# A change to a kernel

A Trainium2 kernel in Tile. Each change is traced through the code before it is run; then its result is given, and at the end why.

## The inputs

From the reference program:

~~~python
D_MODEL = 1024
BATCH = 1
SEQ = 256
DEPTH = 1
HEAD_DIM = 64
NSA_HEADS = D_MODEL // (2 * HEAD_DIM)
NSA_KV_GROUPS = max(1, NSA_HEADS // 4)
NSA_HPG = NSA_HEADS // NSA_KV_GROUPS
NSA_CMP_LEN = 32
NSA_CMP_STRIDE = 16
NSA_CMP_HID = 128
NSA_SEL_BLOCK = 64
NSA_SEL_TOP = 16
NSA_WINDOW = 512
NSA_Q_CHUNK = 64
MOBA_HEADS = D_MODEL // (2 * HEAD_DIM)
MOBA_BLOCK = 256
MOBA_TOP = 3
MOBA_Q_CHUNK = 32
N_EXPERTS = 32
TOP_K = 4
D_FF = 1024
SWIGLU_LIMIT = 7.0
SWIGLU_ALPHA = 1.702
MOE_BLOCK = 128
EPS = 1e-6
NEG = -1e30
FORCE_SCORE = 1e4
NSA_W = NSA_HEADS * HEAD_DIM
NSA_KV_W = NSA_KV_GROUPS * HEAD_DIM
MOBA_W = MOBA_HEADS * HEAD_DIM
MIX_W = NSA_W + MOBA_W
IN_WIDTHS = (NSA_W, NSA_KV_W, NSA_KV_W, NSA_KV_W, NSA_KV_W, NSA_KV_W, NSA_KV_W,
             3 * NSA_HEADS, MOBA_W, MOBA_W, MOBA_W)
IN_W = sum(IN_WIDTHS)
_gather_blocks = jax.vmap(jax.vmap(lambda blocks, idx: blocks[idx]))
DEPTH_2 = 2
N_META = 16
N_MIXERS = 2
SB_HEADS = 16
Q_BLOCK = 128
LRU_BLOCKS = 8
def setup_inputs(seed=0):
    out = dict(first_inputs(seed))
    for name, value in second_inputs(seed + 1).items():
        if name != "x":
            out[name + "_2"] = value
    return out
def setup_inputs(seed=0):
    import zlib
    import numpy as np
    out = dict(_drawn_inputs(seed))
    spreads = {}
    factors = {'ada_b': 2.932,
     'ln1_g': 8.0,
     'ln2_g': 4.435,
     'nsa_q_gain': 8.0,
     'nsa_k_gain': 8.0,
     'nsa_cmp_pos': 3.545,
     'moba_q_gain': 8.0,
     'moba_k_gain': 8.0,
     'router_b': 3.46,
     'exp_b1': 8.0,
     'exp_b2': 42.502,
     'norm_mix_2': 3.074,
     'lru_conv_b_2': 49.584,
     'lru_b_rg_2': 200.0,
     'lru_b_ig_2': 163.539,
     'norm_final_2': 23.533,
     'norm_mlp_2': 6.531}
    for name, (base, spread) in spreads.items():
        noise = np.random.default_rng([zlib.crc32(name.encode()), seed]).standard_normal(out[name].shape)
        drawn = base * np.exp(spread * noise) if base else spread * noise
        out[name] = jnp.asarray(drawn.astype(out[name].dtype))
    for name, factor in factors.items():
        out[name] = (out[name] * factor).astype(out[name].dtype)
    return out
~~~

## The kernel

This version passes the check below. Parts that the changes do not touch are left out, as marked.

~~~python
from contextlib import ExitStack
import numpy as np
import concourse.bass as bass
from concourse import mybir
F32 = mybir.dt.float32
F32R = mybir.dt.float32r
BF16 = mybir.dt.bfloat16
I32 = mybir.dt.int32
U32 = mybir.dt.uint32
AF = mybir.ActivationFunctionType
ALU = mybir.AluOpType
AX = mybir.AxisListType
# ... lines 13 to 16 left out
S = 256
META = 16
NT = META + S
N_EXP = 32
N_WIDE = 2
# ... lines 22 to 42 left out
    mm = np.zeros((128, 16))
# ... lines 44 to 101 left out
class Stream:
    def __init__(self, nc, raw, spl, depth, ahead, cut):
        self.nc, self.raw, self.spl = nc, raw, spl
        self.items, self.units, self.raws = [], [], []
        self.left, self.tiles, self.done = [], {}, {}
        self.base = self.n_load = self.n_split = self.n_get = self.n_raw = 0
        self.ahead, self.cut = ahead, cut
        self.limit = self.hold = None
        self.bufs = [(lambda: raw.tile([128, 2048], F32, name="wraw", tag="wraw"), None, -1)] * depth
    def widen(self, places, until):
        self.bufs = [(p, until, -1) for p in places] + self.bufs
        self.pump()
    def add(self, parts, units):
        i = len(self.items)
        self.left.append(len(units))
        if units == ["raw"]:
            self.raws.append(i)
        else:
            self.units += [(i, u) for u in units]
        self.items.append(parts)
# ... lines 122 to 167 left out
    def get_raw(self):
        i = self.raws[self.n_raw]
        self.n_raw += 1
        def used():
            self.left[i] = 0
            del self.tiles[i]
            self.pump()
        return self.tiles[i], used
def _v(pattern, **kw):
    return lambda t: t.rearrange(pattern, **kw)
# ... lines 178 to 189 left out
class Ker:
    def __init__(self, ctx, tc, A, coff, tap=None):
        self.ctx, self.tc, self.nc, self.A = ctx, tc, tc.nc, A
# ... lines 193 to 195 left out
    def pool(self, name, bufs=1, space=None, ctx=None):
        kw = {"space": space} if space is not None else {}
        return (ctx or self.ctx).enter_context(self.tc.tile_pool(name=name, bufs=bufs, **kw))
    def fill(self, n=1):
        for _ in range(n):
            if self.bg:
                self.bg.pop(0)()
    def at(self, n, f):
# ... lines 204 to 218 left out
        self.nc.scalar.copy(out=hi, in_=x)
        self.nc.vector.tensor_tensor(out=lo, in0=x, in1=hi.bitcast(F32), op=ALU.subtract)
    def mm3(self, o, wh, wl, xh, xl, first, last):
        mm = self.nc.tensor.matmul
        mm(o, lhsT=wh, rhs=xh, start=first, stop=False)
        mm(o, lhsT=wh, rhs=xl, start=False, stop=False)
        mm(o, lhsT=wl, rhs=xh, start=False, stop=last)
# ... lines 226 to 245 left out
        return self.arena.tile(shape, dt, name=name, tag="ar_" + tag)
    def widen(self, tags, until):
        self.st.widen([lambda t=t: self.ar(t, [128, 2048], F32, "wraw_" + t) for t in tags], until)
    def widen_split(self, until):
        st = self.st
        st.widen([lambda: st.spl.tile([128, 2048], F32, name="wraw_s", tag="wsp") for _ in range(5)], until)
    def setup(self):
        nc, A = self.nc, self.A
# ... lines 254 to 260 left out
        def c(name):
            o, n = self.koff[name]
            return self.cst[:, o:o + n]
# ... lines 264 to 273 left out
    def queue_pre(self):
        A, st = self.A, self.st
# ... lines 276 to 317 left out
        for c in range(2):
            cs = slice(c * 512, c * 512 + 512)
# ... lines 320 to 326 left out
    def ada(self, s, pool, tag):
        nc = self.nc
        st = {}
        def bank(name):
            return pool.tile([128, 512], F32, name=name, tag=tag, bufs=1)
        def part(q):
            def go():
                t, used = self.st.get_raw()
                if q == 0:
                    st["ps"] = bank("adap")
                ps = st["ps"][:, 0:256]
                for i in range(2):
                    c = self.cond[:, 2 * q + i:2 * q + i + 1].to_broadcast([128, 32])
                    for j in range(4):
                        o = i * 1024 + j * 256
                        nc.tensor.matmul(ps[32 * j:32 * j + 32], lhsT=c, rhs=t[:, o:o + 256], start=(q == i == 0),
                                         stop=(q == 3 and i == 1))
                used()
                if q == 3:
                    nc.vector.tensor_copy(out=self.acc[:, s % 2], in_=ps)
# ... lines 347 to 357 left out
        st = self.st
        for _ in range(n):
# ... lines 360 to 364 left out
        ps = self.ps_d.tile([128, 512], F32, name="dps", tag="dps")
# ... lines 366 to 374 left out
    def dense_v(self, xh, xl, evac):
        mm = self.nc.tensor.matmul
        ps = [self.ps_d.tile([128, 512], F32, name="dps", tag="dps") for _ in range(2)]
        for u in range(2):
            wh, wl = (x.rearrange("p (k m) -> p k m", k=4) for x in self.st.get())
            for k4 in range(4):
                k = 4 * u + k4
                for c in range(2):
                    cs = slice(c * 128, c * 128 + 128)
# ... lines 384 to 391 left out
    def pre(self):
        nc, A, tc = self.nc, self.A, self.tc
        h = self.h
        X = slice(META, NT)
        ident = self.c("ident")
        with ExitStack() as ctx:
# ... lines 398 to 431 left out
            s1, s0 = self.ada(1, pa, "tp"), self.ada(0, self.ps_m, "ot")
# ... lines 433 to 467 left out
    def mixer(self, H, L):
# ... lines 469 to 475 left out
        ident = self.c("ident")
        nop = lambda: None
# ... lines 478 to 501 left out
        def hid_part(i):
            def go():
                w1, used = self.st.get_raw()
                w1 = w1.rearrange("p (l h) -> p l h", l=16)
                ps = self.ps_m.tile([128, 512], F32, name="hid", tag="m")
                for l in range(16):
                    j = l % 4
                    nc.tensor.matmul(ps[32 * j:32 * j + 32, 0:128], lhsT=kc[i][:, l], rhs=w1[:, l], start=(l < 4),
                                     stop=(l >= 12))
                used()
                x = state["hid", i] = self.vvt[:, 256 + 128 * i:384 + 128 * i]
                nc.vector.tensor_copy(out=x, in_=ps[:, 0:128])
            return go
        def hid_turn(i):
            def go():
                ps = self.ps_m.tile([128, 512], F32, name="hid", tag="m")
                nc.tensor.matmul(ps[:, 0:32], lhsT=state["hid", i], rhs=sel, start=True, stop=True)
                hidden(i, ps)
# ... lines 520 to 540 left out
        kr = pp.tile([128, 4, 32], F32, name="kr")
# ... lines 542 to 565 left out
        def ev_norm(group, i, n):
            def evac(m, ps):
# ... lines 568 to 573 left out
                sg = state[group]
# ... lines 575 to 582 left out
        def scaled(group, i, gain):
            def go():
                t = zs[group][:, i]
                ps = self.ps_m.tile([128, 512], F32, name="hb", tag="m")
                nc.tensor.matmul(ps[:, 0:S], lhsT=self.spread[:, 2 * i:2 * i + 2].rearrange("p a b -> p (a b)"),
                                 rhs=state[group, "r"][:, 0], start=True, stop=True)
                nc.vector.scalar_tensor_tensor(out=t, in0=t, scalar=gain, in1=ps[:, 0:S], op0=ALU.mult, op1=ALU.mult)
# ... lines 590 to 628 left out
        cs = ptt[:, 1792:2048].rearrange("p (a b) -> p a b", a=16)
# ... lines 630 to 658 left out
        def attend(n, t, q, k, v, heads, g, first, last):
# ... lines 660 to 694 left out
            def turn():
                for a in range(2):
                    tp = (self.ps_m if a else pa).tile([128, 512], F32, name="tp", tag="m" if a else "tp")
                    for b in range(3):
                        nc.tensor.transpose(tp[:, b * 128:b * 128 + 128], p[:, a, b * 128:b * 128 + 128], ident)
                    if a:
                        nc.vector.tensor_copy(out=pt[:, a], in_=tp[:, 0:384])
                    else:
                        nc.scalar.copy(out=pt[:, a], in_=tp[:, 0:384])
# ... lines 704 to 716 left out
            return scores, soft, turn, values
        ats = []
        for t in range(4):
            hd2 = (t, t + 4)
            ats.append(attend(2 * t, t, qn[:, t], ksel, lambda a, b: vsw[:, b, 64 * a:64 * a + 64], hd2, gate(1, t), "c", False))
            ats.append(attend(2 * t + 1, t, qn[:, t], kwin, lambda a, b: vsw[:, b, 128 + 64 * a:192 + 64 * a], hd2, gate(2, t),
                              None, True))
        for t in range(4):
            ats.append(attend(8 + t, 4 + t, qm[:, t], kmo[:, t],
# ... lines 726 to 728 left out
        for i in range(n + 2):
            if i == 8:
                n_nsa = len(steps)
            if i >= 2:
                steps.append(ats[i - 2][2])
            if i < n:
                steps.append(ats[i][0])
# ... lines 736 to 740 left out
            steps.append(end)
        self.bg = [cvals, cscores, nop, csoft, nop, cturn] + steps[:n_nsa]
# ... lines 743 to 748 left out
        self.bg = [nop]
# ... lines 750 to 753 left out
        for i in range(2):
            self.dense_v(H, L, lambda c, ps, i=i: nc.scalar.copy(out=vm[:, c, i * 256:i * 256 + 256], in_=ps))
        while state.get("done", -1) < 3:
            self.fill()
        g1 = self.mod[:, 16:24]
        def w_out_half(t0, after):
            for u in range(4):
                wh, wl = (x.rearrange("p (k m) -> p k m", k=4) for x in self.st.get())
                for j in range(2):
                    m = 2 * u + j
                    ms = slice(j * 128, j * 128 + 128)
                    ps = self.ps_d.tile([128, 512], F32, name="dps", tag="dps")
                    for k in range(4):
# ... lines 767 to 770 left out
                        if k % 2:
                            self.fill()
# ... lines 773 to 777 left out
        self.fill(len(self.bg))
        self.side_to(0)
        self.b1a = self.ar("s6", [64, 2048], F32, "b1a")
        for j in range(2):
            nc.sync.dma_start(out=self.b1a[32 * j:32 * j + 32], in_=self.A["exp_b1"][0])
        self.b1 = self.ar("b1", [128, 2048], F32R, "b1")
        self.route_early()
        self.widen(("r0", "r1", "r2", "r3"), self.post_first)
        w_out_half(4, self.route_tile)
    def route_early(self):
        nc, A, pp, oc = self.nc, self.A, self.pp, self.oc
        ident = self.c("ident")
# ... lines 790 to 795 left out
        nc.vector.tensor_tensor(out=self.rwa, in0=rw, in1=a2.unsqueeze(2).to_broadcast([128, 8, 32]), op=ALU.mult)
# ... lines 797 to 802 left out
        self.before, self.onesb = cast("before", BF16, pp), cast("ones", BF16, pp)
# ... lines 804 to 810 left out
    def route_bias(self):
# ... lines 812 to 815 left out
        nc.vector.tensor_tensor(out=t, in0=rw, in1=self.mod[:, 24:32].unsqueeze(2).to_broadcast([128, 8, 32]), op=ALU.mult)
        u = self.xn[:, 0, 256:288]
        nc.vector.tensor_reduce(out=u, in_=t.rearrange("p k e -> p e k"), axis=AX.X, op=ALU.add)
        nc.vector.scalar_tensor_tensor(out=u[0:32], in0=self.c("ident")[0:32, 0:32], scalar=self.V("rb")[0:32], in1=u[0:32],
# ... lines 820 to 826 left out
    def route_tile(self, m):
# ... lines 828 to 837 left out
        def products():
            for c in range(2):
                ts = slice(c * 128, c * 128 + 128)
                nc.tensor.matmul(self.lt[:, 32 * c:32 * c + 32], lhsT=x[:, ts], rhs=self.rwa[:, m], start=(m == c == 0),
                                 stop=(m == 7 and c == 1))
            for c in range(2):
                nc.tensor.transpose(self.nat[c][m // 4][:, m % 4 * 128:m % 4 * 128 + 128], x[:, c * 128:c * 128 + 128],
                                    self.c("ident"))
            if m in (3, 6, 7):
                o, n = {3: (0, 512), 6: (0, 384), 7: (384, 128)}[m]
                for c in range(2):
                    nc.scalar.activation(out=self.xn[:, c, 512:512 + n], in_=self.nat[c][m // 4][:, o:o + n], func=AF.Square, scale=2.0 ** -5,
                                         accum_out=self.ms[:, c, m // 3:m // 3 + 1] if m < 7 else self.ms[:, c, 0:1])
        self.later(products, m == 7)
        if m == 4:
# ... lines 853 to 859 stand in the diff
        nc, A, tc, pp, oc = self.nc, self.A, self.tc, self.pp, self.oc
# ... lines 861 to 867 stand in the diff
        iota = self.c("iota")
        rn = self.rn = self.cp.tile([128, 3, 2], F32, name="rn")
        ms = pp.tile([128, 2], F32, name="mst")
        nc.vector.tensor_reduce(out=ms, in_=self.ms[:, :, 0:3], axis=AX.X, op=ALU.add)
        self.rsqrt(rn[:, 0], ms, rn[:, 1], rn[:, 2])
# ... lines 873 to 880 left out
        def rows(q, c, e):
            o = slice(q * 512, q * 512 + 512)
            r, hi, lo, x = rn[:, 0, c:c + 1], self.h2h[:, c, o], self.h2l[:, c, o], self.nat[c][q]
            if e is nc.scalar:
                e.activation(out=hi, in_=x, func=AF.Copy, scale=r)
            elif e is nc.vector:
                e.scalar_tensor_tensor(out=lo, in0=x, scalar=r, in1=hi.bitcast(F32), op0=ALU.mult, op1=ALU.subtract)
            else:
                nc.scalar.activation(out=xn[:, c, o], in_=x, func=AF.Copy, scale=r)
# ... lines 890 to 915 left out
        slot = self.slotp = pp.tile([128, 2, 32], F32, name="slot")
# ... lines 917 to 920 left out
        self.xs = {}
        pick, self.early = self.gather(0)
        pick()
        rows(0, 1, nc.vector)
        for _ in range(3):
            self.early.pop(0)()
        kr = pp.tile([32, 32], F32, name="keyr")
        kc = pp.tile([32, 4], F32, name="keyc")
        nc.vector.scalar_tensor_tensor(out=kr, in0=rk[0:32, 64:96], scalar=-64.0, in1=oc("keyrow")[0:32], op0=ALU.mult,
# ... lines 930 to 932 left out
        nc.vector.tensor_scalar(out=kr, in0=kr, scalar1=kc[:, 0:1], scalar2=None, op0=ALU.is_gt)
        nc.vector.tensor_reduce(out=kc[:, 1:2], in_=kr, axis=AX.X, op=ALU.add)
        P = self.P = mp.tile([32, 32], F32, name="P")
        nc.vector.tensor_scalar(out=P, in0=iota[0:32, 0:32], scalar1=kc[:, 1:2], scalar2=None, op0=ALU.is_equal)
        ids = self.ps_d.tile([128, 512], F32, name="ids", tag="dps")
        mm(ids[0:1, 0:32], lhsT=self.c("pcol")[0:32, 0:1], rhs=P, start=True, stop=True)
# ... lines 939 to 941 left out
        for c in range(2):
            nc.tensor.transpose(tp[0:32, c * 128:c * 128 + 128], slot[:, c], ident)
        sT = self.sT = self.k1[0:32]
        nc.vector.tensor_copy(out=sT[:, 0:256], in_=tp[0:32, 0:256])
        ps = self.ps_d.tile([128, 512], F32, name="slp", tag="dps")
        for c in range(2):
            mm(ps[:, c * 32:c * 32 + 32], lhsT=sT[:, c * 128:c * 128 + 128], rhs=P, start=True, stop=True)
# ... lines 949 to 955 left out
            nc.scalar.activation(out=self.g4[:, c], in_=mx[:, c, 0:4], func=AF.Exp, bias=sm[:, c:c + 1],
                                 accum_out=sm[:, 2 + c:3 + c])
        nc.vector.tensor_tensor(out=eq, in0=iota[:, 0:32].unsqueeze(1).to_broadcast([128, 8, 32]),
                                in1=ixf.rearrange("p c j -> p (c j)").unsqueeze(2).to_broadcast([128, 8, 32]), op=ALU.is_equal)
        self.P2 = mp.tile([128, 32], F32R, name="P2")
# ... lines 961 to 971 stand in the diff
        nc = self.nc
        r = pool.tile([128, 2], F32, name="gr")
        nc.vector.reciprocal(out=r, in_=self.sm[:, 2:4])
        g = pool.tile([128, 2, 4], F32, name="gn")
        nc.vector.tensor_tensor(out=g, in0=self.g4, in1=r.unsqueeze(2).to_broadcast([128, 2, 4]), op=ALU.mult)
        eg = pool.tile([128, 8, 32], F32, name="geq")
        nc.vector.tensor_tensor(out=eg, in0=self.eq, in1=g.rearrange("p c j -> p (c j)").unsqueeze(2).to_broadcast([128, 8, 32]),
# ... lines 979 to 983 left out
    def gates_t(self, G, ps):
        for c in range(2):
            self.nc.tensor.transpose(ps[0:32, c * 128:c * 128 + 128], G[:, c], self.c("ident"))
        return ps[0:32, 0:256]
    def gate_steps(self):
        nc, mp = self.nc, self.arena
        self.GT = mp.tile([32, S], F32, name="GT")
        self.SG = mp.tile([128, 512], F32R, name="SG")
        sg0 = self.ar("sg", [32, 512], F32, "sg0")
        gates = []
        def by_token():
            gates.append(self.gates(self.ep))
        def by_expert():
            g = self.gates_t(gates[0], self.pm.tile([128, 512], F32, name="gtt", tag="m"))
            nc.vector.tensor_copy(out=self.sT[:, 256:512], in_=g)
            nc.scalar.copy(out=self.GT, in_=g)
        def by_place():
            tq = self.pm.tile([128, 512], F32, name="slp", tag="m")
            nc.tensor.matmul(tq[0:32], lhsT=self.P, rhs=self.sT, start=True, stop=True)
            nc.gpsimd.tensor_copy(out=self.SG[64:128], in_=self.c("negsel")[64:128, 0:1].to_broadcast([64, 512]))
            nc.scalar.copy(out=self.SG[0:32], in_=tq[0:32])
            nc.vector.tensor_tensor(out=sg0, in0=tq[0:32], in1=self.SG[0:32].bitcast(F32), op=ALU.subtract)
            nc.scalar.copy(out=self.SG[32:64], in_=sg0)
        def bias2(m):
            def go():
                pb = self.pm.tile([128, 512], F32, name="pb", tag="m")
                nc.tensor.matmul(pb[:, 0:S], lhsT=self.b2[:, m * 128:m * 128 + 128], rhs=self.GT, start=True, stop=True)
                nc.vector.scalar_tensor_tensor(out=self.h[:, m, META:NT], in0=pb[:, 0:S], scalar=self.mod[:, 40 + m:41 + m],
# ... lines 1012 to 1018 stand in the diff
            ov = self.ov = mp.tile([32, S], F32, name="ov")
            nc.vector.tensor_scalar(out=ov, in0=self.sT[:, 0:256], scalar1=kc[:, 0:1], scalar2=None, op0=ALU.is_ge)
            nc.vector.tensor_reduce(out=kc[:, 1:2], in_=ov, axis=AX.X, op=ALU.add)
            self.nov = mp.tile([1, 1], I32, name="nov")
            self.over = kc
        def count():
            po = self.pm.tile([128, 512], F32, name="nov", tag="m")
            nc.tensor.matmul(po[0:1, 0:1], lhsT=self.over[:, 1:2], rhs=self.one[0:32], start=True, stop=True)
            nc.vector.tensor_copy(out=self.nov, in_=po[0:1, 0:1])
        nop = lambda: None
        return [nop, by_token, nop, by_expert, nop, by_place, beyond, nop, count], [bias2(m) for m in range(8)]
    def overflow(self):
        nc, A, tc = self.nc, self.A, self.tc
        h = self.h
        X = slice(META, NT)
        n = nc.values_load(self.nov[0:1, 0:1], min_val=0, max_val=1024, skip_runtime_bounds_check_because="a count of tokens")
        with tc.If(n > 0):
            ep, pm = self.ep, self.pm
# ... lines 1037 to 1039 left out
            for k in range(8):
                rb = pm.tile([128, 512], F32, name="ovt", tag="m")
                for c in range(2):
                    nc.tensor.transpose(rb[:, c * 128:c * 128 + 128], xr[:, c, k * 128:k * 128 + 128], self.c("ident"))
                nc.scalar.activation(out=h2[:, k], in_=rb[:, 0:S], func=AF.Identity, bias=self.mod[:, 24 + k:25 + k],
                                     scale=self.a2[:, k:k + 1])
            ovd = tc.dram_tile([32, S], F32, name="ovd")
            g = self.gates_t(self.gates(ep), pm.tile([128, 512], F32, name="ovt", tag="m"))
            nc.vector.tensor_tensor(out=self.ov, in0=self.ov, in1=g, op=ALU.mult)
            nc.sync.dma_start(out=ovd, in_=self.ov)
            with tc.For_i(0, N_EXP, 1) as e:
                wb = self.ar("s5", [128, 2048], F32, "ovb")
                gb, bb = wb[:, 1024:1024 + S], wb[:, 1536:1552]
                nc.sync.dma_start(out=gb, in_=ovd[bass.ds(e, 1), :].to_broadcast([128, S]))
                nc.sync.dma_start(out=bb, in_=A["exp_b1"][0, bass.ds(e, 1), :].rearrange("a (m p) -> p (a m)", p=128))
                act = self.ar("s6", [128, 8, S], F32, "ova")
                for m in range(8):
                    w = self.ar("s1", [128, 2, 8, 128], F32, "ovw")
                    for j in range(2):
                        o = j * 1024 + m * 128
                        nc.sync.dma_start(out=w[:, j], in_=A["exp_w1"][0, bass.ds(e, 1), :, o:o + 128]
                                          .rearrange("a (k p) n -> p (a k) n", p=128))
                    pu = self.pu.tile([128, 2, 512], F32, name="ovp", tag="y")
                    pu = [pu[:, j, 0:S] for j in range(2)]
                    for j in range(2):
                        for k in range(8):
                            nc.tensor.matmul(pu[j], lhsT=w[:, j, k], rhs=h2[:, k], start=(k == 0), stop=(k == 7))
                    gl = ep.tile([128, 2, S], F32, name="ovx", tag="S")
                    g, l = gl[:, 0], gl[:, 1]
                    nc.vector.tensor_scalar(out=g, in0=pu[0], scalar1=bb[:, m:m + 1], scalar2=7.0, op0=ALU.add, op1=ALU.min)
                    nc.vector.tensor_scalar(out=l, in0=pu[1], scalar1=bb[:, 8 + m:9 + m], scalar2=7.0, op0=ALU.add,
# ... lines 1071 to 1073 left out
                    nc.scalar.activation(out=g, in_=g, func=AF.Sigmoid, scale=1.702)
                    nc.vector.tensor_tensor(out=act[:, m], in0=l, in1=g, op=ALU.mult)
                for m in range(8):
                    w = self.ar("s1", [128, 8, 128], F32, "ovw2")
                    nc.sync.dma_start(out=w, in_=A["exp_w2"][0, bass.ds(e, 1), :, m * 128:m * 128 + 128]
                                      .rearrange("a (k p) n -> p (a k) n", p=128))
                    py = pm.tile([128, 512], F32, name="ovy", tag="m")[:, 0:S]
                    for k in range(8):
                        nc.tensor.matmul(py, lhsT=w[:, k], rhs=act[:, k], start=(k == 0), stop=(k == 7))
                    y = ep.tile([128, S], F32, name="ovo", tag="gj")
# ... lines 1084 to 1086 left out
    GROUPS = [[(0, 2, 64)], [(2, 4, 64)], [(6, 4, 64)], [(10, 2, 64), (30, 1, 128)], [(12, 4, 64)], [(16, 4, 64)],
              [(20, 2, 64), (31, 1, 128)], [(22, 4, 64)], [(26, 4, 64)]]
    def queue_moe(self):
        A, st = self.A, self.st
        st.hold = len(st.units)
        self.jobs = []
# ... lines 1093 to 1101 stand in the diff
                return slice(p, p + 1)
            if p not in regs:
# ... lines 1104 to 1123 stand in the diff
        with ExitStack() as ctx:
            self.ep = self.pool("ep", ctx=ctx)
            self.pu = self.pool("pu", 1, PSUM, ctx=ctx)
            self.pm = self.pool("pm", 2, PSUM, ctx=ctx)
            n = len(self.jobs)
            ctxs = {}
            self.b2 = self.ep.tile([32, 1024], F32, name="b2")
            nc.scalar.dma_start(out=self.b2, in_=self.A["exp_b2"][0])
            self.bg, bias2 = self.gate_steps()
            early = self.early
            self.gather_bank = lambda: self.pm.tile([128, 512], F32, name="gp", tag="m")
            for i in range(n + 1):
# ... lines 1136 to 1143 stand in the diff
                    self.mm1(self.jobs[i], c, tiles, early)
                    self.fill(len(self.bg))
                    first, second = self.act_steps(self.jobs[i], ctxs[i])
                    self.bg += first
                    if i == 0:
                        self.fill(2)
                out = []
                if i >= 1:
# ... lines 1152 to 1154 left out
                    out = self.mm2(self.jobs[i - 1], ctxs.pop(i - 1))
# ... lines 1156 to 1160 left out
            self.fill(len(self.bg))
            self.st.hold = None
            self.st.cut = "P"
            self.st.split_to(self.st.n_get + 2)
    def gather(self, gi):
        nc = self.nc
        runs, tot = [], 0
        for p0, J, s in self.GROUPS[gi]:
            runs.append((p0, J, s, slice(tot, tot + J * s)))
            tot += J * s
        slots = self.slotp
        if gi:
            sel = self.ep.tile([128, 2, 256], F32R, name="S", tag="S")
        else:
            sel = self.ar("sg", [128, 2, 128], F32R, "S0")
        xs = self.xs[gi] = self.ar(f"s{1 + gi % 2}", [128, 8, 256], F32, "xs")
        def pick():
            for c in range(2):
                for p0, J, s, r in runs:
                    nc.vector.tensor_tensor(out=sel[:, c, r].rearrange("p (j s) -> p j s", j=J),
                                            in0=slots[:, c, p0:p0 + J].unsqueeze(2).to_broadcast([128, J, s]),
                                            in1=self.c("iota")[:, 0:s].unsqueeze(1).to_broadcast([128, J, s]),
                                            op=ALU.is_equal)
        def tile(k):
            def go():
                g = self.gather_bank()[:, 0:tot]
                ks = slice(k * 128, k * 128 + 128)
                for i, x in enumerate((self.h2h, self.h2l)):
                    for c in range(2):
                        nc.tensor.matmul(g, lhsT=x[:, c, ks], rhs=sel[:, c, 0:tot], start=(i == c == 0), stop=(i == c == 1))
                nc.vector.tensor_scalar(out=xs[:, k, 0:tot], in0=g, scalar1=self.a2[:, k:k + 1],
# ... lines 1192 to 1288 stand in the diff
            y = self.pu.tile([128, 2, 512], F32, name="y", tag="y")
            yf = y.rearrange("p a b -> p (a b)")
# ... lines 1291 to 1307 stand in the diff
        for a, x in ((slice(0, 512), y[0]), (slice(512, 1024), y[1])) if job is self.jobs[-1] else ((slice(0, 1024), yf),):
            nc.scalar.activation(out=yh[:, a], in_=x, func=AF.Copy, scale=gs)
            nc.vector.scalar_tensor_tensor(out=yl[:, a], in0=x, scalar=gs, in1=yh[:, a].bitcast(F32), op0=ALU.mult,
                                           op1=ALU.subtract)
        st = c["st"]
        h = self.h
        def combine(q):
            def go():
                if job is self.jobs[-1] and q == 2:
                    ps = self.pu.tile([128, 2, 512], F32, name="cb", tag="y")[:, 0]
                else:
                    ps = self.pm.tile([128, 512], F32, name="cb", tag="m")
                for m2 in range(2):
                    m = 2 * q + m2
                    o = ps[:, m2 * 256:m2 * 256 + 256]
                    mm(o, lhsT=yh[:, m * 128:m * 128 + 128], rhs=st, start=True, stop=False)
                    mm(o, lhsT=yl[:, m * 128:m * 128 + 128], rhs=st, start=False, stop=True)
                for m2 in range(2):
                    m = 2 * q + m2
                    o = ps[:, m2 * 256:m2 * 256 + 256]
                    nc.vector.scalar_tensor_tensor(out=h[:, m, META:NT], in0=o, scalar=self.mod[:, 40 + m:41 + m],
                                                   in1=h[:, m, META:NT], op0=ALU.mult, op1=ALU.add)
            return go
        return [combine(q) for q in range(4)]
    def queue_post(self):
        A, st = self.A, self.st
        self.post_first = len(st.items)
# ... lines 1335 to 1355 left out
    def post(self):
        nc = self.nc
        A = self.A
        with ExitStack() as ctx:
            pc = self.pc = self.pool("post", ctx=ctx)
# ... lines 1361 to 1365 left out
    def norm_in(self, name, j, n, by_token=False):
        nc = self.nc
        hi = self.hi = self.pc.tile([128, 8, NT], F32R, name="hn_hi")
        lo = self.lo = self.pc.tile([128, 8, NT], F32R, name="hn_lo")
# ... lines 1370 to 1372 left out
        def norm(k, src, part=None):
            while pend:
                pend.pop(0)()
            if part != 1:
                g = self.V(name, 8 * j + k)
                nc.scalar.activation(out=hi[:, k, :n], in_=src, func=AF.Copy, scale=g)
                pend.append(lambda: nc.vector.scalar_tensor_tensor(
                    out=lo[:, k, :n], in0=src, scalar=g, in1=hi[:, k, :n].bitcast(F32), op0=ALU.mult, op1=ALU.subtract))
            if part == 0:
                pend.pop()()
# ... lines 1383 to 1385 left out
            else:
                sq = self.pc.tile([128, NT], F32, name="sq", tag="nsq", bufs=2)[:, :n]
# ... lines 1388 to 1391 left out
            if part == 1:
                if k < 2:
                    sums.append(sq)
# ... lines 1395 to 1400 left out
            elif k == 0:
                sums.append(sq)
                return
            else:
                acc = self.pc.tile([128, NT], F32, name="sq", tag="nsum", bufs=2)[:, :n]
                before = sums[0]
                pend.append(lambda: nc.vector.tensor_tensor(out=acc, in0=before, in1=sq, op=ALU.add))
                sums[0] = acc
                if k == 7:
                    while pend:
                        pend.pop(0)()
# ... lines 1412 to 1422 left out
    def factors(self, n, power):
        nc = self.nc
        rs = self.pc.tile([128, NT], F32, name="rs")[:, :n]
        nc.scalar.activation(out=rs, in_=self.ss[:, :n], func=AF.Ln, bias=self.eps)
        nc.scalar.activation(out=rs, in_=rs, func=AF.Exp, scale=power)
        return rs
    def dense(self, tiles, n, evac, start=None, x=None, at=(0, 5), hold=False, n0=0):
        hi, lo = x or (self.hi[:, :, n0:], self.lo[:, :, n0:])
        held = None
        if x:
            tiles = list(tiles)
            two = [([w.rearrange("p (k m) -> p k m", k=8) for w in self.st.get()],
                    self.ps_d.tile([128, 512], F32, name="dps", tag="dps")) for _ in range(2)]
            for ks in (range(6), range(6, 8)):
                for m, ((wh, wl), ps) in zip(tiles, two):
# ... lines 1438 to 1441 left out
            tiles = tiles[2:]
# ... lines 1443 to 1463 left out
        mm = self.nc.tensor.matmul
# ... lines 1465 to 1511 left out
    def sb_steps(self, t):
# ... lines 1513 to 1515 left out
        st = {}
        mm = nc.tensor.matmul
# ... lines 1518 to 1525 left out
            nc.tensor.transpose(tr[:, 0:128], vT[:, META:META + 128], self.c("ident"))
            nc.tensor.transpose(tr[:, 128:256], vT[:, META + 128:NT], self.c("ident"))
# ... lines 1528 to 1597 left out
        def sum_m():
            def sums(c):
                z = c[:, 0:NT]
                mm(z, lhsT=self.negtrim, rhs=st["hm"], start=True, stop=False)
                for a in range(2):
                    cs = slice(16 - 16 * a, 144 - 16 * a)
# ... lines 1604 to 1635 left out
    def post_layer0(self, h):
        nc = self.nc
        with ExitStack() as ctx:
# ... lines 1639 to 1643 left out
            pc, A = self.pc, self.A
# ... lines 1645 to 1685 left out
            first = [bank(self.ps_d, "dps")] * 2 + [bank(self.ps_o, t, bufs=1) for t in ("vtr", "sum")]
# ... lines 1687 to 1696 left out
            O, P = (lambda k: self.o_hi[:, k]), (lambda k: self.o_lo[:, k])
# ... lines 1698 to 1733 left out
    def post_layer1(self, h):
        nc = self.nc
        with ExitStack() as ctx:
            sp = self.pool("lru", ctx=ctx)
            cs = sp.tile([128, 8], F32, name="cs")
# ... lines 1739 to 1782 left out
                g2 = ps_g.tile([128, NT], F32, name="gi")
# ... lines 1784 to 1832 left out
        self.mlp(h, 1, META, S, last=True)
    def final(self, h, uh, ul, rs, sp, ctx):
# ... lines 1835 to 1837 left out
        def turn(c, k4):
            tr = self.ps_d.tile([128, 512], F32, name="ftr", tag="dps")
            for k in range(4):
                nc.tensor.transpose(tr[:, k * 128:k * 128 + 128], h[:, k4 * 4 + k, META + c * 128:META + c * 128 + 128],
                                    self.c("ident"))
            nc.vector.tensor_copy(out=hx[:, c, k4 * 512:k4 * 512 + 512], in_=tr)
        ps = [ps_f.tile([128, 512], F32, name=f"f{i}", bufs=1) for i in range(4)]
        mm = nc.tensor.matmul
        def products(k, w, c, n):
            cs, ns = slice(c * 128, c * 128 + 128), slice(n * 512, n * 512 + 512)
# ... lines 1848 to 1854 left out
        def half(c, n):
            ns = slice(n * 512, n * 512 + 512)
# ... lines 1857 to 1860 left out
        def finish(c):
# ... lines 1862 to 1867 left out
            for n in range(2):
                ns = slice(n * 512, n * 512 + 512)
# ... lines 1870 to 1878 left out
        ws = [self.st.get() for _ in range(4)]
# ... lines 1880 to 1885 left out
def build(ctx, tc, A, coff, tap=None, stages=("pre", "moe", "post")):
# ... lines 1887 to 1890 left out
        K.st = Stream(nc, K.pool("raw", 4), K.pool("spl", 5), 4, 4, "PPD")
# ... lines 1892 to 1904 left out
def kernel(**inputs):
# ... lines 1906 to 1914 left out
    arrays, A = {}, {}
    for name, a in list(inputs.items()) + [("keep", keep), ("once", once), ("vecs", vecs), ("x0", x0)]:
        a = np.ascontiguousarray(a)
        arrays[f"in_{name}"] = a
        A[name] = nc.dram_tensor(f"in_{name}", a.shape, mybir.dt.from_np(a.dtype), kind="ExternalInput").ap()
    A["out"] = nc.dram_tensor("out_0", (1, S, 1024), F32, kind="ExternalOutput").ap()
# ... lines 1921 to 1925 left out
~~~

## The check

Each version is built for the chip and then run in the instruction-level simulator with its race detector on. The run must end, and the outputs must be finite and agree with the reference within bounds. A version can fail by a data race, a semaphore race, a deadlock, NaN or inf, wrong values, a read of memory that it has not written, or a refusal by the build. The simulator fills memory that was never written with NaN and refuses most reads of bytes that still belong to an earlier tile. Tile gives a tile its slot at its first write; tiles of one tag take their slots in the order in which the code first writes them, while other ready work may be reordered; a deadlock over slots is found when the kernel is built. The race detector takes semaphore waits and drains, with what follows from them, as order. Queue order serves between TensorE's matmuls and transposes, except in the row-tile case below; on another engine it does not order a compute instruction's write after an earlier compute instruction's read, whatever the distance. It also counts as data races, when nothing orders them, two engines on one PSUM bank and 32-partition quadrant, reads included; two matmuls from different row tiles of one tiling mode into one bank and quadrant; and two Pool instructions in which different Q7 cores both read or both write the same 16 partitions, the cores being counted from each operand's start partition. A wait on an engine's compute instruction covers its earlier compute instructions. Most reads of SBUF or PSUM bytes last written under another tensor's name are refused, padding included.

## Change 1, to the kernel above

~~~diff
--- before.py
+++ after.py
@@ -853,7 +853,7 @@
             nc.scalar.copy(out=self.b1[0:64], in_=self.b1a)
             nc.gpsimd.tensor_copy(out=self.b1[64:128], in_=self.c("negsel")[64:128, 0:1].to_broadcast([64, 2048]))
             nc.gpsimd.tensor_tensor(out=self.b1[32:64], in0=self.b1a[32:64], in1=self.b1[32:64].bitcast(F32), op=ALU.subtract)
-            self.widen(("s6",), self.known - 8)
+            self.widen(("s6",), self.known)
         if m == 1:
             self.route_bias()
     def route(self):
@@ -861,7 +861,7 @@
         h = self.h
         X = slice(META, NT)
         ident = self.c("ident")
-        self.widen(("s0",), self.known)
+        self.widen(("s0",), self.known + 16)
         self.widen_split(self.post_first)
         mp = self.arena
         mm = nc.tensor.matmul
@@ -961,11 +961,9 @@
         self.e2 = mp.tile([128, 32], F32R, name="e2")
         for x in (self.P2, self.e2):
             nc.gpsimd.tensor_copy(out=x[64:128], in_=self.c("negsel")[64:128, 0:1].to_broadcast([64, 32]))
-        n = N_EXP - N_WIDE
         for j in range(2):
             js = slice(32 * j, 32 * j + 32)
-            nc.gpsimd.tensor_scalar(out=self.P2[js, 0:n], in0=P[:, 0:n], scalar1=0.5, scalar2=None, op0=ALU.mult)
-            nc.gpsimd.tensor_copy(out=self.P2[js, n:32], in_=P[:, n:32])
+            nc.gpsimd.tensor_copy(out=self.P2[js], in_=P)
             nc.gpsimd.tensor_copy(out=self.e2[js], in_=ident[js, js])
         self.st.limit = None
     def gates(self, pool):
@@ -1012,7 +1010,7 @@
                                                in1=self.h[:, m, META:NT], op0=ALU.mult, op1=ALU.add)
             return go
         def beyond():
-            kr = self.ep.tile([32, 32], F32, name="keyr")
+            kr = self.ep.tile([128, S], F32, name="gj", tag="gj")[0:32, 0:32]
             kc = self.ep.tile([32, 2], F32, name="keyc")
             nc.vector.tensor_tensor(out=kr, in0=self.P, in1=self.oc("caprow")[0:32], op=ALU.mult)
             nc.vector.tensor_reduce(out=kc[:, 0:1], in_=kr, axis=AX.X, op=ALU.add)
@@ -1093,9 +1091,9 @@
         for gi, runs in enumerate(self.GROUPS):
             o = 0
             for p0, n, s in runs:
-                for p in range(p0, p0 + n):
-                    self.jobs.append((p, s, gi, o))
-                    o += s
+                for p in range(p0, p0 + n, 128 // s):
+                    self.jobs.append((tuple(range(p, p + 128 // s)), gi, o))
+                    o += 128
         regs = {}
         def expert(p):
             if p < 2:
@@ -1104,20 +1102,22 @@
                 regs[p] = self.nc.values_load(self.ids[0:1, p:p + 1], engines=(ET.SP,), min_val=0, max_val=N_EXP - 1,
                                               skip_runtime_bounds_check_because="a place in a permutation")
             return bass.ds(regs[p], 1)
-        def add_w1(p):
+        def add_w1(ps):
             for k in range(8):
-                st.add([(lambda t: t, lambda p=p, k=k: A["exp_w1"][0, expert(p), k * 128:k * 128 + 128, :]
-                         .rearrange("a p n -> p (a n)"))], ["raw"])
-        def add_w2(p):
+                for p in ps:
+                    st.add([(lambda t: t, lambda p=p, k=k: A["exp_w1"][0, expert(p), k * 128:k * 128 + 128, :]
+                             .rearrange("a p n -> p (a n)"))], ["raw"])
+        def add_w2(ps):
             for k in range(4):
-                st.add([(_v("p (k n) -> p k n", k=2), lambda p=p, k=k: A["exp_w2"][0, expert(p), k * 256:k * 256 + 256, :]
-                         .rearrange("a (k p) n -> p (a k) n", p=128))], ["raw"])
+                for p in ps:
+                    st.add([(lambda t: t, lambda p=p, k=k: A["exp_w2"][0, expert(p), k * 256:k * 256 + 256, :]
+                             .rearrange("a (p k) n -> p (a k n)", k=2))], ["raw"])
         for i, j in enumerate(self.jobs):
             add_w1(j[0])
-            if i:
+            if i == 0:
+                self.known = st.limit = len(st.items)
+            else:
                 add_w2(self.jobs[i - 1][0])
-            if i == 1:
-                self.known = st.limit = len(st.items)
         add_w2(self.jobs[-1][0])
     def moe(self):
         nc, tc = self.nc, self.tc
@@ -1136,8 +1136,8 @@
                 if i < n:
                     c = ctxs[i] = {}
                     pick, tiles = None, []
-                    if i + 1 < n and self.jobs[i + 1][2] != self.jobs[i][2]:
-                        pick, tiles = self.gather(self.jobs[i + 1][2])
+                    if i + 1 < n and self.jobs[i + 1][1] != self.jobs[i][1]:
+                        pick, tiles = self.gather(self.jobs[i + 1][1])
                         pick()
                     if i > 1 and bias2:
                         self.at(0, bias2.pop(0))
@@ -1192,97 +1192,91 @@
                                         scalar2=self.mod[:, 24 + k:25 + k], op0=ALU.mult, op1=ALU.add)
             return go
         return pick, [tile(k) for k in range(8)]
+    def spread_slots(self, ps, table, tag):
+        x = self.ep.tile([128, 128], F32R, name=tag, tag=tag)
+        self.nc.gpsimd.tensor_copy(out=x.rearrange("p (j s) -> p j s", j=len(ps)),
+                                   in_=table[:, ps[0]:ps[0] + len(ps)].unsqueeze(2).to_broadcast([128, len(ps), 128 // len(ps)]))
+        return x
     def mm1(self, job, c, tiles, early):
         nc = self.nc
-        p, C, gi, o = job
-        us = c["u"] = [self.pu.tile([128, 2, 512], F32, name="u", tag=t) for t in ("a" if p else "y", "b")]
+        ps, gi, o = job
+        first = job is self.jobs[0]
+        us = c["u"] = [self.pu.tile([128, 2, 512], F32, name="u", tag=t) for t in ("y" if first else "a", "b")]
         u = [us[n // 2][:, n % 2] for n in range(4)]
         mm = nc.tensor.matmul
         xs = self.xs[gi]
-        for q in range(4):
-            for _ in range(3 if q == 0 else 2):
-                if early:
-                    early.pop(0)()
-            ws = [self.st.get_raw() for _ in range(2)]
+        C = 128 // len(ps)
+        pk = self.spread_slots(ps, self.P2, "pk")
+        for k in range(8):
+            if early:
+                early.pop(0)()
+            ws = [self.st.get_raw() for _ in ps]
             for n in range(4):
                 ns = slice(n * 512, n * 512 + 512)
                 for j, (w, _) in enumerate(ws):
-                    k = 2 * q + j
-                    if C == 64:
-                        mm(u[n][64 * j:64 * j + 64], lhsT=xs[:, k, o:o + 64], rhs=w[:, ns], start=(q == 0), stop=(q == 3))
-                    else:
-                        mm(u[n], lhsT=xs[:, k, o:o + 128], rhs=w[:, ns], start=(k == 0), stop=(k == 7))
-                if q == 1:
-                    mm(u[n], lhsT=self.P2[:, p:p + 1].to_broadcast([128, 128]), rhs=self.b1[:, ns], start=False, stop=False)
-                self.fill()
+                    js = slice(j * C, j * C + C)
+                    mm(u[n][js], lhsT=xs[:, k, o + j * C:o + j * C + C], rhs=w[:, ns], start=(k == 0), stop=(k == 7))
+                if k == 2:
+                    mm(u[n], lhsT=pk, rhs=self.b1[:, ns], start=False, stop=False)
+                if len(ps) == 1 or n % 2:
+                    self.fill()
             for _, used in ws:
                 used()
-            for _ in range(2):
-                if tiles:
-                    tiles.pop(0)()
+            if tiles:
+                tiles.pop(0)()
     def act_steps(self, job, c):
         nc = self.nc
-        p, C, gi, o = job
+        ps, gi, o = job
         ep = self.ep
         us = c["u"]
-        u = [us[n // 2][:, n % 2] for n in range(4)]
         gl = self.ar("s5", [128, 2, 1024], F32, "gl")
         g, l = gl[:, 0], gl[:, 1]
         sg = self.ar("sg", [128, 1024], F32, "sg")
-        R = slice(0, C)
-        def fold(*ns):
-            def go():
-                os = [(g, l)[n // 2][R, (n % 2) * 512:(n % 2) * 512 + 512] for n in ns]
-                for n, o in zip(ns, os):
-                    nc.scalar.copy(out=o, in_=u[n][64:128])
-                for n, o in zip(ns, os):
-                    nc.vector.tensor_tensor(out=o, in0=u[n][R], in1=o, op=ALU.add)
-            return go
-        def clamp():
-            gs, ls = (g[R], l[R]) if C == 64 else [x.rearrange("p a b -> p (a b)") for x in us]
-            nc.vector.tensor_scalar(out=g[R], in0=gs, scalar1=7.0, scalar2=None, op0=ALU.min)
-            nc.scalar.activation(out=sg[R], in_=g[R], func=AF.Sigmoid, scale=1.702)
-            nc.vector.tensor_scalar(out=l[R], in0=ls, scalar1=7.0, scalar2=-7.0, op0=ALU.min, op1=ALU.max)
+        C = 128 // len(ps)
+        gs, ls = [x.rearrange("p a b -> p (a b)") for x in us]
+        def low():
+            nc.vector.tensor_scalar(out=l, in0=ls, scalar1=7.0, scalar2=-7.0, op0=ALU.min, op1=ALU.max)
+        def high():
+            nc.vector.tensor_scalar(out=g, in0=gs, scalar1=7.0, scalar2=None, op0=ALU.min)
+            nc.scalar.activation(out=sg, in_=g, func=AF.Sigmoid, scale=1.702)
         def mul1():
-            nc.vector.scalar_tensor_tensor(out=l[R], in0=l[R], scalar=1.0, in1=g[R], op0=ALU.add, op1=ALU.mult)
+            nc.vector.scalar_tensor_tensor(out=l, in0=l, scalar=1.0, in1=g, op0=ALU.add, op1=ALU.mult)
         def mul2():
-            nc.vector.tensor_tensor(out=l[R], in0=l[R], in1=sg[R], op=ALU.mult)
+            nc.vector.tensor_tensor(out=l, in0=l, in1=sg, op=ALU.mult)
+        def places():
+            c["pe"] = self.spread_slots(ps, self.e2, "pe")
         def slots():
-            ps = self.pm.tile([128, 512], F32, name="sb", tag="m")
-            nc.tensor.matmul(ps, lhsT=self.e2[:, p:p + 1].to_broadcast([128, 128]), rhs=self.SG, start=True, stop=True)
+            t = self.pm.tile([128, 512], F32, name="sb", tag="m")
+            nc.tensor.matmul(t, lhsT=c["pe"], rhs=self.SG, start=True, stop=True)
             st = c["st"] = ep.tile([128, S], F32R, name="st", tag="st", bufs=2)
             pc = self.c("pcol")
-            nc.vector.tensor_scalar(out=st, in0=ps[:, 0:S], scalar1=pc[:, 1:2] if C == 64 else pc[:, 0:1], scalar2=None,
+            nc.vector.tensor_scalar(out=st, in0=t[:, 0:S], scalar1=pc[:, 1:2] if C == 64 else pc[:, 0:1], scalar2=None,
                                     op0=ALU.is_equal)
             gs = c["gs"] = ep.tile([128, 1], F32, name="gs", tag="gs", bufs=2)
             junk = ep.tile([128, S], F32, name="gj", tag="gj")
-            nc.vector.tensor_tensor_reduce(out=junk, in0=st.bitcast(F32), in1=ps[:, S:512], scale=1.0, scalar=0.0,
+            nc.vector.tensor_tensor_reduce(out=junk, in0=st.bitcast(F32), in1=t[:, S:512], scale=1.0, scalar=0.0,
                                            op0=ALU.mult, op1=ALU.add, accum_out=gs)
         def turn(q):
             def go():
                 if q == 0:
                     c["at"] = self.ar("b1" if job is self.jobs[-1] else "s6", [128, 8, 128], F32, "at")
-                n = 8 if C == 64 else 4
                 t = self.pm.tile([128, 512], F32, name="at_ps", tag="m")
-                for k in range(n):
-                    kk = q * n + k
-                    nc.tensor.transpose(t[:, k * C:k * C + C], l[R, kk * 128:kk * 128 + 128], self.c("ident")[R, R])
-                tv = t.rearrange("p (k s) -> p k s", k=n)
-                nc.scalar.copy(out=c["at"][:, q * n:q * n + n, 0:C], in_=tv)
+                for k in range(4):
+                    kk = q * 4 + k
+                    nc.tensor.transpose(t[:, k * 128:k * 128 + 128], l.rearrange("s (q p k) -> s q k p", p=128, k=2)[:, kk // 2, kk % 2], self.c("ident"))
+                nc.scalar.copy(out=c["at"][:, q * 4:q * 4 + 4], in_=t.rearrange("p (k s) -> p k s", k=4))
             return go
         nop = lambda: None
-        if C == 64:
-            if job is self.jobs[-1]:
-                def act():
-                    for f in (fold(0, 1), fold(2, 3), clamp, mul1, mul2):
-                        f()
-                return [act, nop, slots, nop, turn(0)], []
-            return ([fold(2, 3), fold(0, 1)] if p == 0 else [fold(0), fold(1), fold(2), fold(3)]) + [clamp, mul1, mul2], [nop, nop, slots, nop, turn(0)]
-        return [clamp, nop, mul1, mul2], [nop, nop, slots, nop, turn(0), turn(1)]
+        start = [low, high] if job is self.jobs[0] else [high, low]
+        if job is self.jobs[-1]:
+            def act():
+                for f in start + [mul1, mul2]:
+                    f()
+            return [act, places, slots, nop, turn(0), turn(1)], []
+        return start + [mul1, mul2], [nop, places, slots, nop, turn(0), turn(1)]
     def mm2(self, job, c):
         nc = self.nc
-        p, C, gi, o = job
-        ep = self.ep
+        ps, gi, o = job
         if job is self.jobs[-1]:
             y = [self.pu.tile([128, 2, 512], F32, name="y", tag=t)[:, 0] for t in "ab"]
         else:
@@ -1291,17 +1285,18 @@
             y = y[:, 0], y[:, 1]
         at = c["at"]
         mm = nc.tensor.matmul
+        C = 128 // len(ps)
         for q in range(4):
-            w, used = self.st.get_raw()
-            for n in range(2):
-                for j in range(2):
-                    k, ws = 2 * q + j, slice(j * 1024 + n * 512, j * 1024 + n * 512 + 512)
-                    if C == 64:
-                        mm(y[n][64 * j:64 * j + 64], lhsT=at[:, k, 0:64], rhs=w[:, ws], start=(q == 0), stop=(q == 3))
-                    else:
-                        mm(y[n], lhsT=at[:, k, 0:128], rhs=w[:, ws], start=(k == 0), stop=(k == 7))
+            ws = [self.st.get_raw() for _ in ps]
+            for k2 in range(2):
+                for n in range(2):
+                    k, cs = 2 * q + k2, slice(k2 * 1024 + n * 512, k2 * 1024 + n * 512 + 512)
+                    for j, (w, _) in enumerate(ws):
+                        js = slice(j * C, j * C + C)
+                        mm(y[n][js], lhsT=at[:, k, js], rhs=w[:, cs], start=(k == 0), stop=(k == 7))
                 self.fill()
-            used()
+            for _, used in ws:
+                used()
         yy = self.ar("s0", [128, 2, 1024], F32R, "y")
         yh, yl = yy[:, 0], yy[:, 1]
         gs = c["gs"]
~~~

### Trace

1. The hunks, in order.
- a. `widen(("s6",), self.known)`: the lending limit of arena tag s6 moves.
- b. `widen(("s0",), self.known + 16)`: the same for s0.
- c. `P2[js]` becomes a plain GpSimd copy of `P`, and the 0.5 factor goes.
- d. `kr` in `beyond` becomes a view of a tile of tag "gj".
- e. A job is now 128 slots: two experts of 64, or one of 128.
- f. `add_w1` and `add_w2` interleave the experts of a job. The w2 rows become `(p k)`. `known` is set at i == 0.
- g. The gather index moves from `[2]` to `[1]`.
- h. New `spread_slots` on GpSimd with ep tags "pk" and "pe". `mm1` loops over k and writes PSUM tags y/a/b.
- i. `act_steps` loses `fold`, and `turn` uses a stride-2 view of `l`.
- j. `mm2` takes one tile per expert for each q.

2. Jobs. Group 0 gives ((0,1),0,0). Group 3 gives ((10,11),3,0) and ((30,),3,128). Group 8 gives (26,27) at o=0 and (28,29) at o=128. That is 15 pairs and 2 wide jobs, 17 in all. The `gather` columns run 64 per place of a pair and 128 for a wide place, so `xs[:, k, o+j*C:...]` selects place ps[j]. The largest column is 256, the width of `xs`.

3. Stream order against get order. Items are added as w1(0), w1(1), w2(0), w1(2), w2(1) and so on. The `moe` loop calls mm1(i) and then mm2(i-1), which matches. Within a job, `for k ... for p in ps` matches `ws = [get_raw() for _ in ps]` per k, and likewise per q. At most two raw tiles are held at once, as in the old `mm1`.

4. `known`. With B the first MoE item, the old value was B+8+8+4 = B+20. The new value is B+16. All 16 items have p < 2 and need no register, so no load before `st.limit = None` reads `self.ids`.

5. Is s6 still lent when `at` needs it? The limit is B+16, the end of w1(0). All of those items are `used()` inside mm1(0). `turn(0)` of job 0 is in `second`, which is traced after mm1(0). The tag is free by then.

6. Is s0 still lent when `yy` needs it? The limit is B+32, the end of w1(1). mm1(1) releases those items, and `yy = self.ar("s0", ...)` stands at the end of mm2(0), after mm1(1). `pump` is left out, so the strictness of the bound cannot be read. On the half-open reading, both new limits fall exactly on job boundaries.

7. PSUM flags in `mm1`. At k=0, j=0 writes partitions 0-63 of bank u[n] with start, and j=1 writes 64-127 with start. The Trainium skill, "PSUM — Partial Sum Buffer", states that a first matmul clears bits only on the quadrants it writes, so j=1 leaves quadrants 0 and 1 alone. At k=2 the bias matmul covers 128 partitions whose bits are set, and it adds. At k=7 both halves stop. All these matmuls contract over 128 rows from partition 0. They differ by column tile and not by row tile, so TensorE queue order serves. `mm2` has the same shape with y[n][js].

8. Bias value. Each half now holds a full sum over k, so the bias enters once and the factor 0.5 correctly goes. `pk[:, j*64+s] = P2[:, ps[j]]`, so output partition m gets the bias of its own expert. Rows 0-31 and 32-63 select the hi and lo parts of `b1`. Rows 64-127 of `P2` are written by the unchanged negsel copy.

9. Hunk c on GpSimd. `P2[0:32]` and `P2[32:64]` were two writes over disjoint columns each and are now one. Counted from the operand's start partition, cores 0 and 1 read `P` 0-31 in both trips, so no other core reads the same partitions. The removed instruction wrote only columns 0:30, which the copy now covers.

10. Does `spread_slots` meet the rule on Q7 cores? It reads `P2[:, ...]` from partition 0, so core 2 reads partitions 32-47, which the j=1 copy wrote counted as core 0. This is a read after a write on tracked tiles, and Tile adds a wait for such a dependency. Reads against reads: every GpSimd read of `P2` or `e2` is a `spread_slots` call starting at partition 0, so the cores agree among these reads. Every write of `x` also starts at 0. The operands are SBUF only and both are F32R. The broadcast lies on the free dimension.

11. Lifetimes of "pk" and "pe", one buffer each. pk(i+1) is written at the start of mm1(i+1), and the last reader of pk(i) is the bias matmul in mm1(i), traced earlier. In each step list `places` precedes `slots`, which is the only reader of `c["pe"]`, and pe(i+1) comes a job later. Both are fully written, 128 by 128, before their first read.

12. `slots`. Partition m of `t` now holds the slot row and gate row of expert ps[m // 64]. `st` compares with `pcol[:, 1]`, which is defined in lines left out. The old code added two halves through the same `st` for C == 64, which requires that column to be p mod 64. That is also what two experts need. `gs` and `combine` are per partition, and they sum both experts into `h`.

13. The w2 layout. Item q holds row q*256 + 2p + k2 on partition p at columns k2*1024 onward. In the DRAM rearrange `a (p k) n -> p (a k n)` with a of size 1, k and n are adjacent, giving 2048 contiguous elements. In `turn`, `s (q p k) -> s q k p` with p=128 and k=2 gives q=4, and `[:, kk//2, kk%2]` reads feature q*256 + 2p + k2. For kk=0 the features are 0, 2, ..., 254, for kk=5 they are 513 to 767 odd, and for kk=7 they are 769 to 1023 odd. `mm2` pairs `at[:, 2q+k2]` with columns `k2*1024 + n*512`, so the rows agree. The stride of 2 stays inside the partition's row. Both `turn` steps run for every job, so all of `at` is written.

14. `low` and `high`. Each reads a [128, 1024] PSUM view of two banks on VectorE, the form the old wide jobs used, and ScalarE now reads only `g` in SBUF. All 128 partitions of `g`, `l` and `sg` are written before `mul1` and `mul2`. Removing `fold` drops the ScalarE reads of u, and the release of u now rests on the VectorE reads alone. For job 0 `fill(2)` traces both reads, so "y" and "b" are released before mm1(1) and mm2(0).

15. Step placement. A pair job fills 16 times in `mm1` and 8 times in `mm2`, against 4 and 6 steps, and `self.fill(len(self.bg))` flushes after `mm1`. The lines that queue `second` are left out. `early` starts with 8 entries and loses 3 in `route`, leaving tiles 3 to 7. Trip k pops tile k+3 before its matmuls, so `xs[:, k]` is always written first.

16. Tag "gj" and space. `kr` is written and reduced inside `beyond`, during mm1(0), before the first `junk` of job 0. It reads only the 32 by 32 part it wrote. Space per partition grows by 512 B for pk and 512 B for pe, less 128 B for keyr, a net 896 B. The total cannot be formed from the printed lines. PSUM tags are unchanged.

17. Weighing. No fault follows from the printed lines. The riskiest new accesses are the paired accumulation groups in one bank, closed by `js = slice(j * C, j * C + C)` on disjoint quadrants, and the GpSimd read of `P2` and `e2`, closed by the dependency on the copies in `route`. The open points are the 896 B of growth and the stream limits. The forecast is that this version passes.

Verdict before the run: it passes the check (chance of passing: 66 in 100).

### Result

The version deadlocked.

~~~text
DeadlockException: Deadlock detected!
Tile pk_2774 (needed by I-2775, InstTensorCopy from kernel.py::1197) is waiting for a slot of tag 'pk' (without tag= or offset=, a tile's tag is its name) of pool 'ep' (bufs=1); all of that tag's slots are held by pk_2579.
Tile gp_2461 (needed by I-2462, InstMatmult from kernel.py::1190) is waiting for a slot of tag 'm' of pool 'pm' (bufs=2); all of that tag's slots are held by gp_2455, slp_2445.
Tile sg0_2351 (needed by I-2449, InstTensorTensor from kernel.py::1003) is waiting for a slot of tag 'ar_sg' of pool 'arena' (bufs=1); all of that tag's slots are held by S0_2274.
Tile wraw_r2_2483 (needed by I-2484, InstDMACopy from kernel.py::135) is waiting for a slot of tag 'ar_r2' of pool 'arena' (bufs=1); all of that tag's slots are held by wraw_r2_2045.
If the tiles on a line above must be live at the same time, raise bufs= for their tag or give some of them another tag.
  line 1916, in kernel: with _tile.TileContext(nc) as tc:
~~~

## Trying a fix

`sg0_2351` is `sg0` of `gate_steps`, needed by the subtraction in `by_place`. Its slot of "ar_sg" is held by `S0_2274`, the selection of `gather(0)`, which every step of `early` reads. Five of those steps remain at `mm1(0)`. The new loop runs one per trip, so two remain after the third trip. A pair job fills twice per trip, so the sixth step, `by_place`, runs in that trip. Its `slp_2445` keeps an "m" slot until the subtraction. `gp_2455` is the group 1 gather step at the end of the trip; `gp_2461` is the next `early` step, which S0's release needs. The waits close a circle. `wraw_r2_2483` and `pk_2774` are likely stuck behind it. The old trips ran three steps, then two. All five must precede `by_place`; two per trip restore that without another tile.

~~~diff
--- before.py
+++ after.py
@@ -1209,6 +1209,7 @@
         pk = self.spread_slots(ps, self.P2, "pk")
         for k in range(8):
-            if early:
-                early.pop(0)()
+            for _ in range(2):
+                if early:
+                    early.pop(0)()
             ws = [self.st.get_raw() for _ in ps]
             for n in range(4):
~~~

The trips at k = 0, 1 and 2 now run two, two and one steps of `early`, so the last reader of S0 is traced before the sixth fill, which is `by_place`. `sg0` can then take its slot and free `slp`. No tile or byte is added, and the two "m" banks are taken and released in turn as before. What remains is a second fault that the deadlock hid, in the stream limits or the left-out step queue. Chance of passing: 72 in 100.

The patched version passed the check.

The run confirms that draining `early` before `by_place` removes the deadlock; the patched version was not run on a chip. The patch cures the fault and gives up only the one-per-trip spacing. The messages do not say why `gp_2455` is still held; its evacuation on VectorE is traced after the blocked subtraction, so it is likely queued behind it. "All five must precede `by_place`" is stricter than the run shows: that order is enough while `sg0` shares tag "sg" with `S0`, but no run shows that every one of the five has to come first. A separate tag would be another place to mend, at a cost in space. No run tested the stream limits or any other hunk alone.

## Why change 1 failed

The rule comes from the check's statement: a tile gets its slot at its first write, and tiles of one tag are first written in code order. A tile written under a shared tag therefore waits, when all of that tag's slots are held, for every reader of an earlier tile, and those readers must not need slots that the waiting code holds. Before the change, the last steps of `early` were traced after the fourth fill, two fills ahead of `by_place`.

On a chip. The build stops while the instructions are being ordered, so no program exists and nothing reaches a chip.

The trace in hindsight. Step 15 went wrong by omission. Its sentence "Trip k pops tile k+3 before its matmuls, so `xs[:, k]` is always written first" is true, but only `xs` was checked, as if draining `early` later had no other effect. The printed `self.ar("sg", [128, 2, 128], F32R, "S0")` in `gather` and `self.ar("sg", [32, 512], F32, "sg0")` in `gate_steps` share one slot, and `gather_bank` shares tag m (`pm`, 2 buffers) with `tq`. Setting the pops against the fills, trip by trip, shows `sg0` written before the last readers of `S0`.

Step 15 also counted fills "against 4 and 6 steps", omitting the nine gate steps that job 0 runs. Step 16's "PSUM tags are unchanged" is true of the names but passes over the changed order within tag m. Step 1h never listed the new pop and fill rates. Steps 2 and 15 missed what the new job list brings: job 1 is now of group 1, so the gather tiles of group 1 also take slots of tag m inside mm1(0). Step 17's "No fault follows from the printed lines" passes over the pops, the fills and both shared tags, which are printed.

To carry over. When a change alters how often deferred steps are popped or filled, write out the new interleaving trip by trip. For each shared tag, check whether a tile's last reader is traced before the next tile's first write. If it is traced after, check that it does not need, directly or through work queued behind that write, a slot that the waiting write keeps held.
